# A change to a kernel

A Trainium2 kernel in Tile. Each change is traced through the code before it is run; then its result is given, and at the end why.

## The inputs

From the reference program:

~~~python
D_MODEL = 1024
BATCH = 1
SEQ = 1024
DEPTH = 1
GRID_W = 64
CTX_LEN = 256
HG_HEADS = 4
HG_DK = 128
HG_DV = 128
HG_KEY = HG_HEADS * HG_DK
HG_VAL = HG_HEADS * HG_DV
HG_CHUNK = 64
ATT_HEADS = 8
ATT_KV_HEADS = 2
ATT_HEAD_DIM = 64
ATT_GROUPS = ATT_HEADS // ATT_KV_HEADS
ATT_Q = ATT_HEADS * ATT_HEAD_DIM
ATT_KV = ATT_KV_HEADS * ATT_HEAD_DIM
Q_BLOCK = 128
ROPE_AXIS_DIM = ATT_HEAD_DIM // 2
ROPE_THETA = 10000.0
N_EXPERTS = 16
EC_CAPACITY_FACTOR = 2
EXPERT_FF = 1024
IN_SPLITS = (HG_KEY, HG_KEY, HG_KEY, HG_VAL, HG_VAL, ATT_Q, ATT_KV, ATT_KV, D_MODEL, D_MODEL)
IN_COLS = 3 * HG_KEY + 2 * HG_VAL + ATT_Q + 2 * ATT_KV + 2 * D_MODEL
N_MOD = 6
NORM_EPS = 1e-6
kernel_name = "hybrid_hgrn2_gqa_ec_moe_diffusion_layer"
_drawn_inputs = setup_inputs
def setup_inputs(seed: int = 0) -> dict:
    key = jax.random.key(seed)
    ks = jax.random.split(key, 24)
    n = jax.random.normal
    f32 = jnp.float32
    d = D_MODEL
    return {
        "x": n(ks[0], (BATCH, SEQ, d), f32),
        "c": n(ks[1], (BATCH, d), f32),
        "ctx": n(ks[2], (BATCH, CTX_LEN, d), f32),
        "c_ctx": n(ks[3], (d,), f32),
        "w_mod": n(ks[4], (DEPTH, d, N_MOD * d), f32) * (0.5 * d ** -0.5),
        "b_mod": n(ks[5], (DEPTH, N_MOD * d), f32) * 0.02,
        "norm1_g": 1.0 + 0.1 * n(ks[6], (DEPTH, d), f32),
        "norm2_g": 1.0 + 0.1 * n(ks[7], (DEPTH, d), f32),
        "w_in": n(ks[8], (DEPTH, d, IN_COLS), f32) * d ** -0.5,
        "hg_lb_logits": 0.5 * n(ks[9], (2, DEPTH + 1, HG_KEY), f32),
        "hg_norm_g": 1.0 + 0.1 * n(ks[10], (DEPTH, HG_VAL), f32),
        "q_norm_g": 1.0 + 0.1 * n(ks[11], (DEPTH, ATT_HEAD_DIM), f32),
        "k_norm_g": 1.0 + 0.1 * n(ks[12], (DEPTH, ATT_HEAD_DIM), f32),
        "w_branch_a": n(ks[13], (DEPTH, HG_VAL, d), f32) * HG_VAL ** -0.5,
        "w_branch_b": n(ks[14], (DEPTH, ATT_Q, d), f32) * ATT_Q ** -0.5,
        "w_out": n(ks[15], (DEPTH, d, d), f32) * d ** -0.5,
        "w_router": n(ks[16], (DEPTH, d, N_EXPERTS), f32) * d ** -0.5,
        "w_exp_gate": n(ks[17], (DEPTH, N_EXPERTS, d, EXPERT_FF), f32) * d ** -0.5,
        "w_exp_up": n(ks[18], (DEPTH, N_EXPERTS, d, EXPERT_FF), f32) * d ** -0.5,
        "w_exp_down": n(ks[19], (DEPTH, N_EXPERTS, EXPERT_FF, d), f32) * EXPERT_FF ** -0.5,
        "final_norm_g": 1.0 + 0.1 * n(ks[20], (d,), f32),
    }
def setup_inputs(seed=0):
    import zlib
    import numpy as np
    out = dict(_drawn_inputs(seed))
    spreads = {}
    factors = {'ctx': 8.0,
     'c_ctx': 5.05,
     'b_mod': 4.09,
     'norm2_g': 3.033,
     'hg_norm_g': 4.665,
     'q_norm_g': 8.0,
     'k_norm_g': 8.0}
    for name, (base, spread) in spreads.items():
        noise = np.random.default_rng([zlib.crc32(name.encode()), seed]).standard_normal(out[name].shape)
        drawn = base * np.exp(spread * noise) if base else spread * noise
        out[name] = __import__('jax').numpy.asarray(drawn.astype(out[name].dtype))
    for name, factor in factors.items():
        out[name] = (out[name] * factor).astype(out[name].dtype)
    return out
~~~

## The kernel

This version passes the check below. Parts that the changes do not touch are left out, as marked.

~~~python
from contextlib import ExitStack
import numpy as np
from collections import deque
import concourse.bass as bass
import concourse.tile as tile
from concourse import mybir
F32 = mybir.dt.float32
F32R = mybir.dt.float32r
BF = mybir.dt.bfloat16
I32 = mybir.dt.int32
U8 = mybir.dt.uint8
U16 = mybir.dt.uint16
AF = mybir.ActivationFunctionType
OP = mybir.AluOpType
AX = mybir.AxisListType
PSUM = bass.MemoryType.PSUM
DRAM = bass.MemoryType.DRAM
D = 1024
T = 1024
CT = 256
TT = T + CT
EPS = 1e-6
def view(t, off, dims):
    a = t if isinstance(t, bass.AP) else t[:]
    return bass.AP(tensor=a.tensor, offset=a.offset + off, ap=[list(a.ap[0])] + [list(d) for d in dims])
def dram(a, off, dims):
    return bass.AP(tensor=a.tensor, offset=a.offset + off, ap=[list(d) for d in dims])
def layer(tc, A, out, dbg=None, stop=99):
    nc = tc.nc
    with ExitStack() as top:
        top.enter_context(tc.manual_schedule(engines={mybir.EngineType.PE}))
        _layer(tc, nc, top, A, out, dbg or {}, stop)
def _layer(tc, nc, top, A, out, dbg, stop):
    def dump(name, ap):
        if name in dbg:
            nc.sync.dma_start(dbg[name], ap)
    def dumps(name, idx, ap):
        if name in dbg:
            nc.sync.dma_start(dbg[name][idx], ap)
    def mkpool(side="left", **kw):
        if kw.get("space") != DRAM:
            kw["reuse_waits"] = "tile"
            if "space" not in kw:
                kw["side"] = side
        return tc.tile_pool(**kw)
    consts = top.enter_context(mkpool(name="consts", bufs=1))
    spill = top.enter_context(mkpool(name="spill", bufs=1, space=DRAM))
    rt = top.enter_context(mkpool(name="rt", bufs=1))
    wp = top.enter_context(mkpool(name="wp", bufs=1))
    wpx = top.enter_context(ExitStack())
    nw = [0]
    sgx = wpx.enter_context(ExitStack())
    stg = sgx.enter_context(mkpool(name="stg", bufs=3))
    SH = [0]
    def staged(emit_to, n, dst, p, eng=None):
        x = stg.tile([128, 512], F32, name="stg", tag="stg")
        with tc.high_priority(offset=SH[0]):
            (eng or nc.scalar.copy)(x[:, :n], p)
        nc.sync.dma_start(dst, x[:, :n])
    ident = consts.tile([128, 128], F32, name="ident")
    nc.sync.dma_start(ident, A["c_ident"])
# ... lines 62 to 121 left out
    def wload(src, kt, ncols, rowlen, off, hl=None):
        raw = wp.tile([128, 2048], F32, name="raw", tag="raw", bufs=1)
        if not hl:
            hl = [wp.tile([128, 2048], F32R, name="w" + x, tag="w%s%d" % (x, nw[0] % 2)) for x in ("hi", "lo")]
            nw[0] += 1
        hi, lo = hl
# ... lines 128 to 143 left out
    ws.specs = [[(A["w_in"], 8, 256, W_IN, c)] for c in order]
    ws.specs += [[(A[n], 4, 512, 1024, c * 512)] for n in ("w_branch_a", "w_branch_b") for c in range(2)]
    ws.specs += [[(A["w_out"], 8, 256, 1024, c * 256)] for c in range(2)]
    hxp = top.enter_context(ExitStack())
    hx_pool = hxp.enter_context(mkpool(name="hx", bufs=1))
    HX = [[hx_pool.tile([128, 8, 512], F32R, name="hx", tag=f"hx0{i}") for i in range(2)]]
    hcp = top.enter_context(ExitStack())
# ... lines 151 to 154 left out
    pp2x = top.enter_context(ExitStack())
# ... lines 156 to 191 left out
    with ExitStack() as st:
# ... lines 193 to 195 left out
        nc.sync.dma_start(cc[:8], A["c"].rearrange("a (k p) -> (a k) p", p=128))
        nc.sync.dma_start(cc[8:], A["c_ctx"].rearrange("(k p) -> k p", p=128))
        X = {}
        def xload(t):
            X[t] = pool.tile([128, D], F32, name="xt", tag="xt", bufs=4)
            nc.sync.dma_start(X[t], A["ctx"][0, t * 128:(t + 1) * 128] if t < 2 else A["x"][0, (t - 2) * 128:(t - 1) * 128])
# ... lines 202 to 204 left out
        for k in range(8):
            w = wp.tile([128, 2048], F32, name="wm", tag=("whi0", "wlo0", "whi1", "wlo1")[k % 4])
            nc.sync.dma_start(w, dram(A["w_mod"], k * 128 * 6144, [[6144, 128], [1, 2048]]))
# ... lines 208 to 212 left out
        nc.scalar.dma_start(n1, A["norm1_g"].rearrange("a (k p) -> (a k) p", p=128))
        bm = pool.tile([16, 128], F32, name="bm")
        nc.scalar.dma_start(bm, A["b_mod"][0, :2048].rearrange("(k p) -> k p", p=128))
        mf = pool.tile([128, 7, 128], F32, name="mf", tag="xnc")
        nc.gpsimd.dma_start(mf, A["c_masks"])
# ... lines 218 to 285 left out
                                       op0=OP.add, op1=OP.mult)
        def modulate(xt, dst, o, n, j):
            for k in range(8):
                (nc.gpsimd if k in MP else nc.vector).tensor_scalar(xt[:, k], xt[:, k], sv[:, k, j:j + 1], modc[:, k, j:j + 1], op0=OP.mult, op1=OP.add)
                split(dst[0][:, k, o:o + n], dst[1][:, k, o:o + n], xt[:, k])
        modulate(xnc, HC, 0, CT, 1)
        for t in range(10):
            if XB[t] > 7:
                normalise(t)
        for t in range(6):
            if XC[t] > 7:
                turn_in(t)
        (w,), ahead = ws.next()
        dense(natural(*w, to_v(0), range(2)))
        modulate(halves[0], HX[0], 0, 512, 0)
        for t in range(2, 6):
            if t - 2 < XD:
                dense(natural(*w, to_v(0), [t]))
            turn_in(t + 4)
        modulate(halves[1], HX[1], 0, 512, 0)
        ahead()
        dense(natural(*w, to_v(0), range(2 + XD, 10)))
    if stop <= 1:
        return
    def rope_swap(o, x, s, eng):
        for i in range(2):
            u = lambda a, j: a.rearrange("p h (a f) -> p h a f", a=2)[:, :, :, j * 16:j * 16 + 16]
            eng.tensor_tensor(u(o, i), u(x, 1 - i), u(s, i), op=OP.mult)
    def gain_rows(rows, n):
        nc.scalar.dma_start(rows[:, 0], dram(A[n], 0, [[0, 128], [1, 64]]))
        for a in range(2):
            for f in range(2):
                nc.scalar.dma_start(rows[:, 1, a * 32 + f * 16:a * 32 + f * 16 + 16],
                                    dram(A[n], a * 32 + 16 - f * 16, [[0, 128], [1, 16]]))
    LK, KQ = -150, 2
    lbp = consts.tile([128, 2, 4], F32, name="lbp")
    lb1 = consts.tile([128, 2, 4], F32, name="lb1")
    with ExitStack() as st:
        pool = st.enter_context(mkpool("right", name="sa", bufs=2))
        pps = st.enter_context(mkpool(name="saps", bufs=1, space=PSUM))
        lg = pool.tile([16, 128], F32, name="lg", bufs=1)
        nc.scalar.dma_start(lg, A["hg_lb_logits"].rearrange("a l (h p) -> (a l h) p", p=128))
        pl = pps.tile([128, 16], F32, name="pl")
        (w,), ahead = ws.next()
        ahead()
        dense(natural(*w, to_v(1), range(10)))
# ... lines 332 to 346 left out
        for i, n in enumerate(("c_cos", "c_sin")):
            a = pool.tile([128, 8, 64], F32, name="rot", bufs=1, tag="rot%d" % i)
            nc.scalar.dma_start(a, A[n].rearrange("(t p) c -> p t c", p=128))
# ... lines 350 to 358 left out
        with tc.high_priority(offset=LK):
# ... lines 360 to 375 left out
        def keys_turn():
            for g in range(2):
                for t0 in range(0, 10, 4):
                    n = min(4, 10 - t0)
                    kd = [pool.tile([128, 4, 2, 64], F32R, name="kd", tag="kd%d" % i)[:, :n] for i in range(2)]
                    with tc.high_priority(offset=LK):
# ... lines 382 to 401 left out
        for hp in range(2):
            for d in range(2):
# ... lines 404 to 410 left out
                for k in range(4 * hp + 2 * d, 4 * hp + 2 * d + 2):
                    for j in range(2):
                        wm = pool.tile([128, 2048], F32, name="wm", tag="wm")
                        nc.sync.dma_start(wm, dram(A["w_mod"], k * 128 * 6144 + 2048 + j * 2048, [[6144, 128], [1, 2048]]))
# ... lines 415 to 419 left out
        sQ = spill.tile([4, 128, T], F32, name="sQ")
        def to_q(h):
            def emit(g, n, p):
                staged(None, n, sQ[h, :, g - CT:g - CT + n], p)
            return emit
        def q_proj(hp):
            (w,), ahead = ws.next()
            ahead()
            for m in range(2):
                yield from transposed(*w, m, to_q(hp * 2 + m), False)
        dense(q_proj(0))
        sel = pool.tile([128, 8, 8], F32, name="sel", bufs=1)
        nc.gpsimd.memset(sel, 0.0)
        nc.gpsimd.memset(view(sel, 0, [[9, 8]]), 1.0)
        br = pool.tile([8, 512], F32, name="br", bufs=1)
        nc.scalar.dma_start(br, A["b_mod"][0, 2048:].rearrange("(j c) -> j c", c=512))
        pr = pps.tile([8, 512], F32, name="pr")
        for j in range(8):
            nc.tensor.matmul(pr, sel[:, j], acc[:, j * 512:(j + 1) * 512], start=(j == 0), stop=(j == 7))
        nc.vector.tensor_tensor(br, pr, br, op=OP.add)
        nc.sync.dma_start(sMod[0].rearrange("(j c) -> j c", c=512), br)
    hcp.close()
    if stop <= 2:
        return
    sOH = spill.tile([4, 128, T], F32, name="sOH")
    sG = spill.tile([4, 2, 128, 4, 128], F32, name="sG")
    sGT = spill.tile([2, 8, 128, T], F32, name="sGT")
    sAQ = spill.tile([8, 128, 512], F32, name="sAQ")
    FL = 2.9
    kvx = top.enter_context(ExitStack())
    kvp = kvx.enter_context(mkpool("right", name="kv", bufs=1))
    with ExitStack() as st:
        pool = st.enter_context(mkpool("right", name="hg", bufs=1))
        ps = st.enter_context(mkpool(name="hgps", bufs=3, space=PSUM))
        hgn = pool.tile([128, 512], F32, name="hgn")
        nc.sync.dma_start(hgn, dram(A["hg_norm_g"], 0, [[0, 128], [1, 512]]))
        def g_proj(hp):
            def emit(t, p):
                s = stg.tile([128, 512], F32, name="stg", tag="stg")[:, :256]
                nc.scalar.activation(s, p, AF.Sigmoid)
                nc.vector.tensor_tensor(s, s, p, op=OP.mult)
                nc.gpsimd.tensor_tensor(s, s, hgn[:, hp * 256:hp * 256 + 256], op=OP.mult)
                c = t - 2
                for m in range(2):
                    nc.sync.dma_start(sG[hp * 2 + m, c // 4, :, c % 4], s[:, m * 128:m * 128 + 128])
            (w,), ahead = ws.next()
# ... lines 466 to 539 left out
        def states(h, K, Z, acc, tt):
# ... lines 541 to 574 left out
                last = (d, i0, cs, kt)
            fill.run(0.8)
            advance(*last)
            fill.run(2.5)
            outs = []
            for g in range(2):
                gs = pool.tile([128, 4, 128], F32, name="gl", tag="gl", bufs=2)
                nc.sync.dma_start(gs, sG[h, g])
                p = ps.tile([128, 4, 128], F32, name="po", tag="po")
                for j in range(4):
                    c = 4 * g + j
                    cs = slice(c * 128, (c + 1) * 128)
                    nc.tensor.matmul(p[:, j], acc[:, c], V[:, 2 + c], start=True, stop=False)
                    nc.tensor.matmul(p[:, j], Z[:, 1, cs], S[:, 0, c], start=False, stop=False)
                    nc.tensor.matmul(p[:, j], Z[:, 0, cs], S[:, 1, c], start=False, stop=True)
                sq = pool.tile([128, 4, 128], F32, name="sq", tag="sq")
                nc.scalar.activation(sq, p, AF.Square)
                ss = pool.tile([128, 4], F32, name="hss", bufs=2)
                nc.vector.tensor_reduce(ss, sq, axis=AX.X, op=OP.add)
                r = rsqrt(pool, ss, 4, 1.0 / 128, "hr")
                for j in range(4):
                    nc.vector.scalar_tensor_tensor(gs[:, j], p[:, j], r[:, j:j + 1], gs[:, j], op0=OP.mult, op1=OP.mult)
                dumps("ohn", (h, g), gs)
                outs.append(gs)
                fill.run(2.5)
            for g, gs in enumerate(outs):
                pt = ps.tile([128, 4, 128], F32, name="pot", tag="psc")
                for j in range(4):
                    nc.tensor.transpose(pt[:, j], gs[:, j], ident)
                staged(None, 512, sOH[h, :, g * 512:(g + 1) * 512], pt.rearrange("p a b -> p (a b)"))
        for h in range(4):
            if h == 2:
                fill.until("q1")
            a = levels(h)
            fill.until("g%d" % (h // 2))
            states(h, *a)
        fill.until("aq1")
    pp2x.close()
    pj.pop()
    if stop <= 3:
        return
    sOA = spill.tile([4, 128, T], F32, name="sOA")
    sBA = spill.tile([8, 128, T], F32, name="sBA")
    BA, BR, direct = [], [], [None]
    FA, FB = 0.26, 0.28
    QV, F0, F1, SI = (0, 1), 16, 3.4, (1, 6, 11, 16)
    HI, SP_, BK, OK, PA, QI = 2, 600, 2, 10, 1, 14
    HP, LAG, LB = 300, 5, -100
    BP = 6
    NS, NPT = 3, 3
    with ExitStack() as st:
        ps = st.enter_context(mkpool(name="atps", bufs=1, space=PSUM))
        KT = []
        for g in range(2):
            KT.append(kvp.tile([128, 2, TT], F32R, name="kT", tag="K", bufs=2))
            nc.gpsimd.dma_start(KT[g], sKT[g])
        VS = kvp.tile([128, 2, 10, 128], F32R, name="vs", tag="F")
        pool = st.enter_context(mkpool("right", name="at", bufs=1))
        for t0 in range(0, 10, 4):
            n = min(4, 10 - t0)
            x = pool.tile([128, 4, 128], F32, name="av", tag="pT0", bufs=3)[:, :n]
            nc.sync.dma_start(x, sAV[t0:t0 + n].rearrange("t p c -> p t c"))
            for g in range(2):
                split(VS[:, g, t0:t0 + n, :64], VS[:, g, t0:t0 + n, 64:], x[:, :, g * 64:g * 64 + 64])
        rows = pool.tile([128, 4, 64], F32, name="rows", tag="on")
        gain_rows(rows, "q_norm_g")
        cq = pool.tile([128, 8, 64], F32, name="cq")
        sq = pool.tile([128, 8, 64], F32, name="sq")
        for i, (n, a) in enumerate((("c_cos", cq), ("c_sin", sq))):
            nc.scalar.dma_start(a, A[n].rearrange("(t p) c -> p t c", p=128))
            (nc.gpsimd, nc.vector)[i].tensor_tensor(a, a, rows[:, i:i + 1].to_broadcast([128, 8, 64]), op=OP.mult)
# ... lines 646 to 674 left out
        PT, SU = {}, {}
        SEG = ((0, 512, 5), (512, 512, 6), (1024, 256, 7))
        def softmax(t, g, h):
# ... lines 678 to 683 left out
            for a, (c0, n, _) in enumerate(SEG):
# ... lines 685 to 687 left out
                with tc.high_priority(offset=HP):
                    nc.vector.tensor_reduce(m[:, a:a + 1], s, axis=AX.X, op=OP.max)
                ss.append(s)
            hp = tc.high_priority(offset=HP)
            hp.__enter__()
            nc.vector.tensor_scalar(m[:, 4:7], m[:, :3], nsc, None, op0=OP.mult, op1=OP.min, accum_out=m[:, 7:8])
            for a, (c0, n, bufs) in enumerate(SEG):
                p = pool.tile([128, n], F32, name="p", tag="p%d" % a, bufs=bufs)
                nc.scalar.activation(p, ss[a], AF.Exp, bias=m[:, 7:8], scale=sc, accum_out=SU[t, g][:, a, h:h + 1])
                PT[t, g, h, a] = p
            hp.__exit__(None, None, None)
        HL, PV = {}, {}
        def turn(t, g, j):
            p = ps.tile([128, 4, 128], F32, name="ptp", tag="pt", bufs=NPT)
            for h in range(4):
                nc.tensor.transpose(p[:, h], PT[t, g, h, j // 4][:, (j % 4) * 128:(j % 4 + 1) * 128], ident)
            hl = [pool.tile([128, 512], F32R, name="pT", tag="pT%d" % i, bufs=3) for i in range(2)]
            split(hl[0], hl[1], p.rearrange("p a b -> p (a b)"))
            HL[t, g, j] = hl
        def values(t, g, j):
            if j == 0:
                PV[t, g] = ps.tile([128, 4, 128], F32, name="pv", tag="pv")
            hl = HL.pop((t, g, j))
            for i in range(2):
                nc.tensor.matmul(PV[t, g].rearrange("p a b -> p (a b)"), VS[:, g, j], hl[i],
                                 start=(j == 0 and i == 0), stop=(j == 9 and i == 1))
            if j == 9:
                o = pool.tile([128, 4, 128], F32, name="ov", tag="qb")
                nc.scalar.copy(o, PV[t, g])
                PV[t, g] = o
        def back(t, g):
            o = PV.pop((t, g))
            p = ps.tile([128, 4, 128], F32, name="pto", tag="pt", bufs=NPT)
            for h in range(4):
                nc.tensor.transpose(p[:, h], o[:, h], ident)
            rs = pool.tile([128, 4], F32, name="rs", tag="rs", bufs=2)
            nc.vector.tensor_reduce(rs, SU[t, g].rearrange("p a h -> p h a"), axis=AX.X, op=OP.add)
            nc.vector.reciprocal(rs, rs)
            on = pool.tile([128, 4, 64], F32, name="on", tag="on")
            nc.scalar.copy(on, p[:, :, 64:])
            nc.vector.tensor_tensor(on, on, p[:, :, :64], op=OP.add)
            nc.vector.tensor_tensor(on, on, rs[:, :, None].to_broadcast([128, 4, 64]), op=OP.mult)
            dumps("oa", (t, g), on)
            PV[t, g] = on
        def out_turn(t, g):
            on = PV.pop((t, g))
            p = ps.tile([128, 4, 128], F32, name="pto", tag="pt", bufs=NPT)
            for h in range(2):
                nc.tensor.transpose(p[:, h], on[:, 2 * h:2 * h + 2].rearrange("p a d -> p (a d)"), ident)
            if BR:
                d = [BR[i][:, 2 * g:2 * g + 2, t * 128:(t + 1) * 128] for i in range(2)]
                split(d[0], d[1], p[:, :2])
                return
            direct[0] = t, g
            ot = stg.tile([128, 512], F32, name="stg", tag="stg")[:, :256]
            nc.scalar.copy(ot, p[:, :2].rearrange("p a b -> p (a b)"))
            nc.sync.dma_start(sOA[2 * g:2 * g + 2, :, t * 128:(t + 1) * 128].rearrange("k p c -> p k c"),
                              ot.rearrange("p (k c) -> p k c", k=2))
        def branch_in():
            for n in range(2):
                BA.append(hx_pool.tile([128, 2, 4, 512], F32R, name="ba", tag="hx0%d" % n))
                for k in range(4):
                    x = stg.tile([128, 512], F32, name="stg", tag="stg")
                    nc.sync.dma_start(x, sOH[k, :, n * 512:n * 512 + 512])
                    with tc.high_priority(offset=LB):
                        split(BA[n][:, 0, k], BA[n][:, 1, k], x)
                    yield
        def spilled_in():
            t, g = direct[0]
            for k in range(4):
                e = 128 * (t + (k < 2 or g == 1))
                for o in range(0, e, 512):
# ... lines 760 to 762 left out
                    with tc.high_priority(offset=LB):
# ... lines 764 to 787 left out
        for n, (t, g) in enumerate(seq):
# ... lines 789 to 791 left out
            for i in range(20 + LAG - 1):
# ... lines 793 to 796 left out
                if "ge70" in fill.done:
# ... lines 798 to 800 left out
                    if opened % BP == 0 and comes and next(comes[0], 1):
# ... lines 802 to 805 left out
                    softmax(*nxt, SI.index(i))
                fill.run(FB if BR else FA)
                if i % 2 and i >= LAG:
                    values(t, g, (i - LAG) // 2)
                if n and i == BK:
                    back(*seq[n - 1])
                if n and i == OK:
                    out_turn(*seq[n - 1])
                if g == 0 and t < 7 and i == QI:
                    q_turn(t + 1)
        for x in comes:
            for _ in x:
                pass
        pj.extend([lambda: ps.tile([128, 512], F32, name="pj", tag="s", bufs=NS)] * 2)
        fill.run(1.0)
        back(7, 1)
        fill.run(2.0)
        out_turn(7, 1)
        fill.until("ba")
        fill.pause, SH[0] = 0, 0
        del pj[1:]
    kvx.close()
    if stop <= 4:
        return
    H = spill.tile([T, D], F32, name="H")
    ACC = spill.tile([T, D], F32, name="ACC")
    epx = top.enter_context(ExitStack())
    mpx = []
    with ExitStack() as st:
        mpx.append(epx.enter_context(mkpool("right", name="mp", bufs=1)))
        mp = mpx[0]
        epa = epx.enter_context(mkpool("right", name="epa", bufs=1))
        ps = st.enter_context(mkpool(name="mgps", bufs=2, space=PSUM))
        wr = consts.tile([128, 8, 16], F32, name="wr", tag="masks")
        nc.sync.dma_start(wr, A["w_router"][0].rearrange("(k p) e -> p k e", p=128))
        hd = consts.tile([24, 128], F32, name="hd", tag="identr")
        nc.sync.dma_start(hd[:8], dram(A["norm2_g"], 0, [[128, 8], [1, 128]]))
        nc.sync.dma_start(hd[8:], dram(sMod, 1024, [[128, 16], [1, 128]]))
        cols = rt.tile([128, 24], F32, name="cols")
        c0 = rt.tile([128, 16], F32, name="c0")
        def head():
            pv = ps.tile([128, 512], F32, name="pvc", tag="pth")
            nc.tensor.transpose(pv[:, :24], hd, ident[:24, :24])
            nc.vector.tensor_copy(cols, pv[:, :24])
            nc.vector.scalar_tensor_tensor(cols[:, 16:], cols[:, 16:], 1.0, cols[:, :8], op0=OP.add, op1=OP.mult)
        def head2():
            pc = ps.tile([128, 512], F32, name="pc0", tag="pth")
            for k in range(8):
                nc.tensor.matmul(pc[:, :16], cols[:, 8 + k:9 + k].to_broadcast([128, 128]), wr[:, k], start=(k == 0), stop=(k == 7))
            nc.vector.tensor_copy(c0, pc[:, :16])
            nc.vector.tensor_tensor(wr, wr, cols[:, 16:, None].to_broadcast([128, 8, 16]), op=OP.mult)
        MG = [[[mp.tile([128, 4, 512], F32R, name="mg", tag="mg%d%d%d" % (i, c, n)) for n in range(2)] for c in range(2)] for i in range(2)]
        WO = {}
        WO[2] = [epa.tile([128, 2048], F32R, name="wo2", tag="eraw%d" % i) for i in range(2)]
        with ExitStack() as st2:
            pool = st2.enter_context(mkpool("right", name="sg", bufs=1))
            steps = [(c, m, n) for c in range(2) for m in range(4) for n in range(2)]
            SG, GA = {}, 3
            def gates(c, m, n):
                SG[c, m, n] = []
                for b in range(2):
                    sgm = pool.tile([128, 512], F32, name="sgm", tag="sgm%d" % b, bufs=3)
                    nc.sync.dma_start(sgm, sGT[b, 4 * c + m, :, n * 512:n * 512 + 512])
                    nc.scalar.activation(sgm, sgm, AF.Sigmoid)
                    SG[c, m, n].append(sgm)
                x = stg.tile([128, 512], F32, name="ba", tag="stg")
                nc.sync.dma_start(x, sBA[4 * c + m, :, n * 512:n * 512 + 512])
                nc.gpsimd.tensor_tensor(x, x, SG[c, m, n][0], op=OP.mult)
                SG[c, m, n][0] = x
            for i in range(GA):
                gates(*steps[i])
            for i, (c, m, n) in enumerate(steps):
                if m == 0 and n == 0:
                    (w,), ahead = ws.next()
                    ahead()
                if i + GA < len(steps):
                    gates(*steps[i + GA])
                if i == HI:
                    head()
                if i == HI + 1:
                    head2()
                if i == 4:
                    WO[2] = wload(A["w_out"], 8, 256, 1024, 512, WO[2])
                ts = slice(n * 512, n * 512 + 512)
                mo = slice(m * 128, m * 128 + 128)
                o = SG.pop((c, m, n))
# ... lines 892 to 903 left out
        nc.scalar.dma_start(offs, A["c_offs"])
        iota = epc.tile([128, 129], F32, name="iota")
        nc.scalar.dma_start(iota, A["c_iota"])
        pcol = epc.tile([128, 1], F32, name="pcol")
        nc.scalar.dma_start(pcol, A["c_iota"][0:1, :128].rearrange("a p -> p a"))
# ... lines 909 to 922 left out
        WO[3] = wload(A["w_out"], 8, 256, 1024, 768, [pool.tile([128, 2048], F32R, name="wo3%d" % i) for i in range(2)])
# ... lines 924 to 928 left out
        nc.sync.dma_start(n2, dram(A["norm2_g"], 0, [[0, 128], [1, D]]))
        nc.vector.scalar_tensor_tensor(row["s2"], row["s2"], 1.0, n2, op0=OP.add, op1=OP.mult)
        mats = pool.tile([128, 2, 128], F32, name="mats", tag="h", bufs=1)
        nc.scalar.dma_start(mats, A["c_mats"])
# ... lines 933 to 935 left out
        def y_mm(t, c, k0=0, k1=8):
            ts = slice(t % 4 * 128, t % 4 * 128 + 128)
            if (t, c) not in PY:
                if c % 2 == 0 or (t, c) == (7, 3):
                    p = ps.tile([128, 512], F32, name="py", tag="pb%d" % (c == 2 or (c == 1)))
# ... lines 941 to 946 left out
        def y_part(t, c, nc_):
            ts, cs = slice(t * 128, (t + 1) * 128), slice(c * 256, (c + nc_) * 256)
            if c == 0:
                x = pool.tile([128, D], F32, name="xin", tag="xin", bufs=2)
                nc.sync.dma_start(x, A["x"][0, ts])
                x1 = pool.tile([128, D], F32, name="x1", tag="x1", bufs=3)
                ss = pool.tile([128, 4], F32, name="ss2", bufs=2)
                hT = pool.tile([128, 8, 128], F32, name="hT", tag="hT", bufs=1)
                X1[t] = [x, x1, ss, hT]
# ... lines 956 to 973 left out
        def x1_turn(t, c, nc_):
            _, x1, _, hT, *_ = X1[t]
# ... lines 976 to 978 left out
            (nc.vector.tensor_copy if c == 2 else nc.scalar.copy)(hT[:, 2 * c:2 * c + 2 * nc_], p)
        def router(t):
            _, _, _, hT, r = X1.pop(t)
            p = ps.tile([128, 512], F32, name="plg", tag="pth")[:, :16]
            for k in range(8):
                nc.tensor.matmul(p, hT[:, k], wr[:, k], start=(k == 0), stop=(k == 7))
            m = pool.tile([128, 4], F32, name="rm", tag="rm", bufs=2)
            e = pool.tile([128, 16], F32, name="re", tag="re", bufs=2)
            with tc.high_priority(offset=100):
# ... lines 988 to 993 left out
        def spread(t):
            ab = pool.tile([128, 16, 8], F32, name="affb", tag="affb")
            with tc.high_priority(offset=100):
# ... lines 997 to 1014 left out
                    y_part(t, 0, 2)
                    turns.append(lambda: x1_turn(t, 0, 2))
                if c > 1:
                    y_part(t, c, 1)
                    turns.append(lambda: x1_turn(t, c, 1))
            if c == 3:
                turns.append(lambda: router(t))
                turns.extend([lambda: None] * NN + [lambda: spread(t)])
        for c in (1, 3):
            for t in range(2):
                y_mm(t, c)
                after(t, c)
        for t in range(2, 8):
            for c in range(4):
                y_mm(t, c)
                for _ in range(TN[t]):
                    if turns:
                        turns.popleft()()
                after(t, c)
        while turns:
            turns.popleft()()
    wpx.close()
    if stop <= 5:
        return
    EE, RB, RH = 2, 1, 3
# ... lines 1040 to 1046 stand in the diff
    slots = [(epe, "early%d" % i) for i in range(EE)] + [(wp, "raw")] + mgs[0]
    slots += [(epa, "eraw%d" % i) for i in range(2)] + mgs[1] + [(wp, "w%s%d" % (x, i)) for i in range(2) for x in ("hi", "lo")]
    slots += [(epb, "eraw%d" % i) for i in range(RB)]
    CAP = 128
    pos = rt.tile([128, 16, 8], BF, name="pos")
    aux = rt.tile([128, 8, 16, 5], BF, name="aux")
    with ExitStack() as st:
        pool = st.enter_context(mkpool(name="tk", bufs=1))
        ps = st.enter_context(mkpool(name="tkps", bufs=1, space=PSUM))
        w3 = pool.tile([128, 8, 16], F32, name="w3")
        nc.gpsimd.tensor_copy(aux[:, :, :, 0], iota[:, :8, None].to_broadcast([128, 8, 16]))
        nc.gpsimd.tensor_copy(aux[:, :, :, 1], pcol[:, :, None].to_broadcast([128, 8, 16]))
        nc.gpsimd.tensor_copy(aux[:, :, :, 2], aff)
        nc.gpsimd.tensor_tensor(w3, aff, aux[:, :, :, 2], op=OP.subtract)
        nc.gpsimd.tensor_copy(aux[:, :, :, 3], w3)
        nc.gpsimd.tensor_tensor(aux[:, :, :, 4], w3, aux[:, :, :, 3], op=OP.subtract)
        base = None
        cand = of16[:, 0:1]
        for i in range(10):
            sh = 27 - 3 * i
# ... lines 1067 to 1112 left out
        base = basei
        pt = ps.tile([128, 128], F32, name="ptr")
        nc.tensor.transpose(pt, base.bitcast(F32).to_broadcast([128, 128]), ident)
        thr = pool.tile([128, 16], F32, name="thr")
        nc.vector.tensor_copy(thr, view(pt, 0, [[8, 16]]))
        tb = thr[:, None, :].to_broadcast([128, 8, 16])
        ge = pool.tile([128, 8, 2, 16], BF, name="ge")
        nc.vector.tensor_tensor(ge[:, :, 0], aff, tb, op=OP.is_gt)
        nc.vector.tensor_tensor(ge[:, :, 1], aff, tb, op=OP.is_equal)
        gt8 = pool.tile([128, 16], BF, name="gt8")
        with nc.allow_low_precision("counts up to 8"):
            nc.vector.tensor_reduce(gt8, ge[:, :, 0].rearrange("p t e -> p e t"), axis=AX.X, op=OP.add)
        pp2 = ps.tile([128, 8, 2, 16], F32, name="pp2")
        nc.tensor.matmul(pp2.rearrange("p a b c -> p (a b c)"), tri, ge.rearrange("p a b c -> p (a b c)"), start=True, stop=False)
        for j in range(7):
            nc.tensor.matmul(pp2[:, j + 1:].rearrange("p a b c -> p a (b c)"), onesb,
                             ge[:, j:j + 1].rearrange("p a b c -> p a (b c)").to_broadcast([128, 7 - j, 32]),
                             start=False, stop=False)
        nc.tensor.matmul(pp2[:, :, 1], onesb, gt8[:, None, :].to_broadcast([128, 8, 16]), start=False, stop=True)
        w = pool.tile([128, 8, 2, 16], F32, name="w")
        nc.vector.tensor_tensor(w, pp2, ge, op=OP.mult)
        nc.vector.tensor_tensor(pos.rearrange("p e t -> p t e"), w[:, :, 0], w[:, :, 1], op=OP.add)
        dump("pos", pos)
    if stop <= 6:
        return
    with ExitStack() as st:
        ep = st.enter_context(mkpool(name="ep", bufs=1))
        ps = st.enter_context(mkpool(name="eps", bufs=2, space=PSUM))
        g2 = epc.tile([128, D], F32, name="g2", tag="ar")
        GI, ohs = {}, [None]
        spare = [slots.pop()]
        eh = st.enter_context(mkpool(name="eh", bufs=1))
        def route(e):
            oh = epc.tile([128, 128, 8], BF, name="oh", tag="ar16")
            nc.vector.tensor_tensor(oh, iob, pos[:, e:e + 1].to_broadcast([128, 128, 8]), op=OP.is_equal)
            ohs[0] = oh
            p = ps.tile([128, 4, 128], F32, name="px", tag="pt")
            for t in range(8):
                nc.tensor.matmul(p[:, 0, :5], oh[:, :, t], aux[:, t, e], start=(t == 0), stop=(t == 7))
            idx = ep.tile([128, 1], I32, name="idx", tag="idx", bufs=3)
            ax = ep.tile([128, 8], F32, name="ax", tag="ax", bufs=3)
            nc.vector.tensor_scalar(idx, p[:, 0, 0:1], 128.0, p[:, 0, 1:2], op0=OP.mult, op1=OP.add)
            nc.vector.tensor_copy(ax[:, :5], p[:, 0, :5])
            nc.vector.scalar_tensor_tensor(ax[:, 6:7], ax[:, 0:1], 128.0, ax[:, 1:2], op0=OP.mult, op1=OP.add)
            gt = ep.tile([128, 1], F32, name="gt", tag="gt", bufs=3)
            nc.vector.tensor_tensor(ax[:, 5:6], ax[:, 2:3], ax[:, 3:4], op=OP.add)
            nc.vector.tensor_tensor(gt, ax[:, 5:6], ax[:, 4:5], op=OP.add)
            xe = ep.tile([128, D], F32, name="xe", tag="xe", bufs=1)
            nc.gpsimd.indirect_dma_start(out=xe, out_offset=None, in_=H,
                                         in_offset=bass.IndirectOffsetOnAxis(ap=idx[:, :1], axis=0))
            GI[e] = (idx, gt, xe, ax)
        XT = {}
        def enter(e, g):
            if g == 0:
                XT[e] = [ep.tile([128, 8, 128], F32R, name="xeT", tag="xeT%d" % i) for i in range(2)]
            hl, xe = XT[e], GI[e][2]
# ... lines 1169 to 1171 left out
            with tc.high_priority(offset=HE):
                split(hl[0][:, 4 * g:4 * g + 4], hl[1][:, 4 * g:4 * g + 4], p, XL)
# ... lines 1174 to 1189 left out
        def mmx(p, x, w, kh, hooks={}):
            for k, _ in enumerate(mm3g(p, (lambda k: x[0][:, 4 * kh + k], lambda k: x[1][:, 4 * kh + k]),
                                       (lambda k: w[0][:, k], lambda k: w[1][:, k]), 4, first=(kh == 0), last=(kh == 1))):
                if k in hooks:
                    hooks[k]()
        def hid_turn(hT, hd, n):
            if n == 0:
                h = ep.tile([128, 2, 8, 128], F32R, name="hdT", tag="hdT")
                hT[:] = [h[:, 0], h[:, 1]]
# ... lines 1199 to 1201 left out
            with tc.high_priority(offset=HE):
                split(hT[0][:, 4 * n:4 * n + 4], hT[1][:, 4 * n:4 * n + 4], p, HL)
        with tc.high_priority(offset=1000):
            route(0)
            if WM:
                pw = ps.tile([128, 512], F32, name="pw", tag="py")
# ... lines 1208 to 1212 left out
        for e in range(16):
            idx, gt, _, ax = GI.pop(e)
            x = XT.pop(e)
            hT, hds = [], []
            for n in range(2):
                pgu = []
                for i, nm in enumerate(("w_exp_gate", "w_exp_up")):
                    p = ps.tile([128, 512], F32, name="pgu", tag="pgu%d" % i)
                    for kh in range(2):
                        mmx(p, x, chunk(A[nm], e, n, kh), kh)
                        if n == 1 and i == 0 and kh == 0:
                            hid_turn(hT, hds[0], 0)
# ... lines 1225 to 1228 left out
                with tc.high_priority(offset=HE):
# ... lines 1230 to 1232 left out
            py = [ps.tile([128, 512], F32, name="pye", tag="py") for n in range(2)]
            hooks = {HK[0]: lambda: hid_turn(hT, hds[1], 1)}
            if e < 15:
                hooks.update({HK[1 + g]: lambda g=g: enter(e + 1, g) for g in range(2)})
            if e < 15:
                for kh in range(2):
                    for n in range(2):
                        o = 4 * (2 * kh + n)
                        mmx(py[n], hT, chunk(A["w_exp_down"], e, n, kh), kh, {k - o: f for k, f in hooks.items()})
                ye = eh.tile([128, D], F32, name="ye", tag="ye")
                for n in range(2):
                    cs = slice(n * 512, n * 512 + 512)
                    with tc.high_priority(offset=HE):
                        nc.vector.scalar_tensor_tensor(ye[:, cs], py[n], gt, g2[:, cs], op0=OP.mult, op1=OP.mult)
                nc.gpsimd.indirect_dma_start(out=ACC, out_offset=bass.IndirectOffsetOnAxis(ap=idx[:, :1], axis=0),
                                             in_=ye, in_offset=None, compute_op=OP.add)
                continue
            tm = ep.tile([128, 8], F32, name="tm")
            nc.vector.tensor_scalar(tm, iota[:, :8], -128.0, ax[:, 6:7], op0=OP.mult, op1=OP.add)
            oh = ep.tile([128, 8, 128], F32R, name="ohl", tag="xe")
            nc.vector.tensor_tensor(oh, iota[:, None, :128].to_broadcast([128, 8, 128]),
                                    tm[:, :, None].to_broadcast([128, 8, 128]), op=OP.is_equal)
            wd = [[chunk(A["w_exp_down"], e, n, kh) for kh in range(2)] for n in range(2)]
            X2, SS = {}, {}
            q, tag = slots.pop(0)
            fg = q.tile([128, 2, D], F32, name="fg", tag=tag)[:, 0]
            nc.sync.dma_start(fg, dram(A["final_norm_g"], 0, [[0, 128], [1, D]]))
            for t in range(0, 8, 2):
                q, tag = slots.pop(0)
                x2 = q.tile([128, 2, D], F32, name="x2", tag=tag)
                nc.sync.dma_start(x2, ACC[t * 128:t * 128 + 256].rearrange("(a p) c -> p a c", p=128))
                X2[t], X2[t + 1] = x2[:, 0], x2[:, 1]
            YL = {}
            def last_ye(n):
                cs = slice(n * 512, n * 512 + 512)
                y = eh.tile([128, 512], F32, name="yl", tag="ye")
                hl = [ep.tile([128, 512], F32R, name="ylp", tag="xeT%d" % i).rearrange("p c -> p c") for i in range(2)]
                with tc.high_priority(offset=HE):
                    nc.vector.scalar_tensor_tensor(y, py[n], gt, g2[:, cs], op0=OP.mult, op1=OP.mult)
                    split(hl[0], hl[1], y)
                YL[n] = hl
            def last_add(t, n):
                cs = slice(n * 512, n * 512 + 512)
                p = ps.tile([128, 512], F32, name="pl", tag="pgu%d" % (t % 2))
                for i in range(2):
                    nc.tensor.matmul(p, oh[:, t], YL[n][i], start=(i == 0), stop=(i == 1))
                if n == 0:
                    SS[t] = ep.tile([128, 4], F32, name="fss", bufs=8)
                with tc.high_priority(offset=(HE if t < PT else 0) if n == 0 else (HN if t < PN else 0)):
                    nc.vector.tensor_tensor(X2[t][:, cs], X2[t][:, cs], p, op=OP.add)
                    sq = epc.tile([128, 512], F32, name="fsq", tag="ar16")
                    nc.scalar.activation(sq, X2[t][:, cs], AF.Square, scale=1.0 / 32, accum_out=SS[t][:, n:n + 1])
                if n == 0 and t in PF:
                    nc.gpsimd.tensor_tensor(X2[t][:, cs], X2[t][:, cs], fg[:, cs], op=OP.mult)
# ... lines 1287 to 1297 stand in the diff
                        nc.gpsimd.tensor_scalar(ss[:, 2:3], ss[:, :1], ss[:, 1:2], EPS, op0=OP.add, op1=OP.add)
                        nc.gpsimd.tensor_tensor(ss[:, 3:4], ss[:, 2:3], mhalf[:, :1], op=OP.pow)
                if t >= LT:
                    u = t - LT
                    if u in PF:
                        nc.scalar.activation(X2[u][:, :512], X2[u][:, :512], AF.Copy, scale=SS[u][:, 3:4])
                        nc.vector.scalar_tensor_tensor(X2[u][:, 512:], X2[u][:, 512:], SS[u][:, 3:4], fg[:, 512:], op0=OP.mult, op1=OP.mult)
                    else:
                        nc.vector.scalar_tensor_tensor(X2[u], X2[u], SS[u][:, 3:4], fg, op0=OP.mult, op1=OP.mult)
                    nc.sync.dma_start(out[0, u * 128:(u + 1) * 128], X2[u])
    epx.close()
def consts_np():
    t = np.arange(128)
    masks = np.zeros((128, 7, 128), np.float32)
    for l in range(7):
        h = 1 << l
        masks[:, l] = (t[:, None] // (2 * h) == t[None] // (2 * h)) & (t[:, None] // h != t[None] // h)
    inv = 10000.0 ** (-np.arange(0, 32, 2, dtype=np.float32) / np.float32(32))
    tk = np.arange(T)
    ang = np.stack([(tk // 64)[:, None] * inv, (tk % 64)[:, None] * inv], 1).astype(np.float32)
# ... lines 1318 to 1327 left out
def kernel(**inputs):
# ... lines 1329 to 1331 left out
    arrays, A = {}, {}
    host = {n: np.ascontiguousarray(inputs[n]) for n in _INS}
    host.update(consts_np())
    for n, a in host.items():
        arrays["in_" + n] = a
        A[n] = nc.dram_tensor("in_" + n, a.shape, mybir.dt.from_np(a.dtype), kind="ExternalInput").ap()
    out = nc.dram_tensor("out_0", (1, T, D), F32, kind="ExternalOutput").ap()
    with tile.TileContext(nc) as tc:
        layer(tc, A, out)
    r = run_bass_kernel_spmd(nc, [arrays], core_ids=[0])
    return r.results[0]["out_0"]
~~~

## The check

Each version is built for the chip and then run in the instruction-level simulator with its race detector on. The run must end, and the outputs must be finite and agree with the reference within bounds. A version can fail by a data race, a semaphore race, a deadlock, NaN or inf, wrong values, a read of memory that it has not written, or a refusal by the build. The simulator fills memory that was never written with NaN and refuses most reads of bytes that still belong to an earlier tile. Tile gives a tile its slot at its first write; tiles of one tag take their slots in the order in which the code first writes them, while other ready work may be reordered; a deadlock over slots is found when the kernel is built. The race detector takes semaphore waits and drains, with what follows from them, as order. Queue order serves between TensorE's matmuls and transposes, except in the row-tile case below; on another engine it does not order a compute instruction's write after an earlier compute instruction's read, whatever the distance. It also counts as data races, when nothing orders them, two engines on one PSUM bank and 32-partition quadrant, reads included; two matmuls from different row tiles of one tiling mode into one bank and quadrant; and two Pool instructions in which different Q7 cores both read or both write the same 16 partitions, the cores being counted from each operand's start partition. A wait on an engine's compute instruction covers its earlier compute instructions. Most reads of SBUF or PSUM bytes last written under another tensor's name are refused, padding included.

## Change 1, to the kernel above

~~~diff
--- before.py
+++ after.py
@@ -1040,7 +1040,8 @@
     HL, XL = None, None
     HE, SP, WM = 200, 2, 11
     HK = (3, 9, 12)
-    LT, PF, PT, PN, HN = 2, range(7), 8, 0, 200
+    LA = (0, 2, 4, 4, 0)
+    LT, PF, PT, PN, HN = 2, (3, 4, 5, 6, 7), 8, 0, 200
     nchunk, was = [0], []
     epb = epx.enter_context(mkpool("right", name="epb", bufs=1))
     mgs = [[(mpx[0], "mg%d%d%d" % (i, c, n)) for c in range(2) for i in range(2)] for n in range(2)]
@@ -1287,11 +1288,13 @@
             mmx(py[0], hT, wd[0][0], 0, {1: lambda: hid_turn(hT, hds[1], 1)})
             mmx(py[0], hT, wd[0][1], 1)
             last_ye(0)
-            mmx(py[1], hT, wd[1][0], 0, {3: lambda: [last_add(t, 0) for t in range(2)]})
-            mmx(py[1], hT, wd[1][1], 1, {k: (lambda k=k: [last_add(t, 0) for t in ((2, 3), (4, 5), (6, 7))[k]]) for k in range(3)})
+            mmx(py[1], hT, wd[1][0], 0, {3: lambda: [last_add(t, 0) for t in range(LA[0])]})
+            mmx(py[1], hT, wd[1][1], 1, {k: (lambda k=k: [last_add(t, 0) for t in range(LA[k], LA[k + 1])]) for k in range(3)})
             last_ye(1)
             for t in range(8 + LT):
                 if t < 8:
+                    for u in range(max(LA[3], t + LA[4]), min(8, t + LA[4] + 1)) if t else range(LA[3], min(8, LA[4] + 1)):
+                        last_add(u, 0)
                     last_add(t, 1)
                     ss = SS[t]
                     with tc.high_priority(offset=HE):
~~~

### Trace

1. Inventory of the diff.
 - Hunk 1 adds `LA = (0, 2, 4, 4, 0)` and narrows `PF` from `range(7)` to `(3, 4, 5, 6, 7)`. `PF` selects the Pool multiply on `X2[t]` and the split output form.
 - Hunk 2a redraws the hooks on `py[1]`, which call `last_add(t, 0)`. These touch PSUM tags `pgu0`/`pgu1`, `YL[0]` (tags `xeT0`/`xeT1`), `SS[t]` and `X2[t]`.
 - Hunk 2b adds an inner loop in the tail that calls `last_add(u, 0)` after `last_ye(1)`.

2. Coverage of the first halves. `range(LA[0])` is range(0), so the hook at 3 does nothing. In the second `mmx`, k=0 gives range(0, 2), k=1 gives range(2, 4) and k=2 gives range(4, 4), which is empty. Tiles 0 to 3 are therefore added before `last_ye(1)`.
 In the tail, t=0 gives range(4, min(8, 1)), empty. t=1 gives range(max(4, 1), 2), empty, and t=2 and t=3 are empty too. t=4 gives range(4, 5), and t=5, 6, 7 give one tile each. Each of the eight tiles is added exactly once, and `last_add(u, 0)` precedes `last_add(t, 1)` for the same tile. `SS[4]` to `SS[7]` exist before `ss = SS[t]` reads them. No tile is lost or doubled.

3. `PF` change. For u in 0..2 neither half is pre-multiplied by `fg`, and the `else` line multiplies the whole row by `SS` and `fg`. For u in 3..7 `last_add` multiplies the first half by `fg[:, cs]` and the output stage scales it by `AF.Copy`, while the second half takes `fg[:, 512:]`. Tile 7 joins that form consistently. The square is written before the Pool multiply, which writes what the square reads, so Tile tracks that order. The arithmetic holds.

4. PSUM. `p` uses `pgu%d` with `ps` at `bufs=2`. In the tail at t=4 both calls use `pgu0`, two slots. Each is read by a vector add on `X2[t]` and then freed; that add does not need a later matmul. Nothing circular arises from these banks by themselves.

5. Slots of `YL`. `last_ye(n)` makes `hl = [ep.tile([128, 512], F32R, name="ylp", tag="xeT%d" % i) ...]` with no `bufs`. The pool is `ep = st.enter_context(mkpool(name="ep", bufs=1))`, and the `enter` tiles of the same tags give no `bufs` either. Each of `xeT0` and `xeT1` therefore has one slot. Its size is that of the 8x128 F32R tile, 4096 bytes a partition, but a slot holds one tile at a time, so the 2048-byte `ylp` tiles do not share it.

6. Does `YL[0]` die before `YL[1]` needs the slot? Formerly all eight `last_add(t, 0)` calls were traced in the hooks, before `last_ye(1)`. Now `nc.tensor.matmul(p, oh[:, t], YL[n][i], ...)` with n=0 still runs for tiles 4 to 7 after `last_ye(1)`. `YL[0]` is a separate dictionary entry holding the old tiles, so those reads name the old tile. A release depends on all of a tile's accessors, so both slots are held until the matmuls of `last_add(7, 0)`.

7. Can PE reach those matmuls? `tc.manual_schedule(engines={mybir.EngineType.PE})` keeps PE in written order, and the Trainium skill's PSUM page says matmuls start and complete in program order. The PE sequence after `mmx(py[1], ...)` is:
 - t=0: `last_add(0, 1)`, reading `YL[1]`;
 - t=1, 2, 3: `last_add(t, 1)`, reading `YL[1]`;
 - t=4: `last_add(4, 0)`, reading `YL[0]`, then `last_add(4, 1)`;
 - t=7: `last_add(7, 0)`, the final reader of `YL[0]`.

8. Closing the loop. The first write of `YL[1]` is `split(hl[0], hl[1], y)` in `last_ye(1)`. It needs `xeT0` and `xeT1`, hence the end of `last_add(7, 0)`. That matmul stands behind `last_add(0, 1)` on PE, which needs the output of that same split. The priority `HE` on the split does not create a slot. The cycle is split of n=1, matmul (0, 1), matmuls (4..7, 0), release of `YL[0]`, split of n=1.

9. Other users. `y` with tag `ye` has its reader in the split of the same call, so n=0's `y` frees normally. `oh` sits in tag `xe`, which has no later taker. `fsq` in `ar16` is reused per call with its reader in the same call; the bufs of `epc` are left out but do not bear on the cycle.

10. Weighing. The arithmetic and coverage are sound, so there is no earlier value fault, and no read of overwritten bytes can come first because slot allocation blocks the write. The slot cycle depends on no timing: one slot per tag and a fixed PE order make it certain. The forecast is a deadlock over `xeT0`/`xeT1`, found while the kernel is built.

Verdict before the run: it deadlocks (chance of passing: 3 in 100).

### Result

The version deadlocked.

~~~text
DeadlockException: Deadlock detected!
Tile ylp_16950 (needed by I-16953, InstTensorCopy from kernel.py::76) is waiting for a slot of tag 'xeT0' of pool 'ep' (bufs=1); all of that tag's slots are held by ylp_16891.
If the tiles on a line above must be live at the same time, raise bufs= for their tag or give some of them another tag.
  line 1342, in kernel: with tile.TileContext(nc) as tc:
~~~

## Trying a fix

Step 8 found this cycle: `ylp_16950`, written by the split of `last_ye(1)`, waits for the one slot of `xeT0`, held by `ylp_16891` of `last_ye(0)`. The repair must keep both halves live; one 4096-byte tile per tag holds both without further space.

~~~diff
--- before.py
+++ after.py
@@ -1265,8 +1265,9 @@
                 X2[t], X2[t + 1] = x2[:, 0], x2[:, 1]
             YL = {}
+            YP = [ep.tile([128, 2, 512], F32R, name="ylp", tag="xeT%d" % i) for i in range(2)]
             def last_ye(n):
                 cs = slice(n * 512, n * 512 + 512)
                 y = eh.tile([128, 512], F32, name="yl", tag="ye")
-                hl = [ep.tile([128, 512], F32R, name="ylp", tag="xeT%d" % i).rearrange("p c -> p c") for i in range(2)]
+                hl = [a[:, n] for a in YP]
                 with tc.high_priority(offset=HE):
                     nc.vector.scalar_tensor_tensor(y, py[n], gt, g2[:, cs], op0=OP.mult, op1=OP.mult)
~~~

Each tag now takes one tile, first written by `last_ye(0)` after the last gate and up matmuls, and `last_ye(1)` fills its other half, so no slot is awaited between them. The size equals that of `xeT`, so the SBUF total stays. Every read covers a written half. The remaining risk is a fault that the build stop hid, in the reordered adds over `fsq`, `pgu0` or left-out code; their printed order shows no cycle. Chance of passing: 90 in 100.

The patched version passed the check.

The patched version passed, so the build finds no slot cycle and the outputs agree in the simulator; it was not run on a chip. The patch cures the fault and gives up no part of the change: `LA`, `PF` and the late adds of tiles 4 to 7 stay. "no slot is awaited between them" holds for `xeT0` and `xeT1` only: `y` of n=1 still waits for the one slot of `ye` in pool `eh`.

## Why change 1 failed

A slot holds one live tile of its tag, as the message and `bufs=1` show, and a hand-ordered engine cannot run a later matmul ahead of one that waits for that slot. Before the change all eight `last_add(t, 0)` calls stood in the hooks, ahead of `last_ye(1)`, so PE had every reader of the n=0 tiles behind it.

On a chip. The build stops while the instructions are being ordered, so no program exists and nothing reaches a chip.

The trace in hindsight. The forecast was right. Step 8 decided it, resting on the single slot of step 5, the late readers of step 6 and the written PE order of step 7; these hold. The result settles that the build finds the cycle and that `xeT0` is a tag waited for. One clause of step 9 is false: `fsq` has no reader in its call, since `sq` is only written by the `AF.Square` activation, whose wanted result is `accum_out`. The cycle does not rest on it. Step 9 left the `bufs` of `epc` to unprinted lines, and nothing rested on that either. The patched version kept the order of the adds and passed, which bears out that the order was harmless once both halves could be live.

To carry over. When a change moves some readers of a tile past the first write of the next tile with the same tag, count the tag's `bufs` and check whether a hand-ordered engine places a reader of the new tile ahead of the last reader of the old one.
